# A change to a kernel

A Trainium2 kernel in Tile for eight cores. Each change is traced through the code before it is run; then its result is given, and at the end why.

## The inputs

From the reference program:

~~~python
D_MODEL = 1024
BATCH = 1
SEQ = 1024
DEPTH = 2
HEAD_DIM = 64
N_MIX_HEADS = D_MODEL // HEAD_DIM
HEADS_A = (3 * N_MIX_HEADS) // 8
HEADS_B = (3 * N_MIX_HEADS) // 8
HEADS_C = N_MIX_HEADS - HEADS_A - HEADS_B
Q_LORA = D_MODEL // 4
KV_LORA = D_MODEL // 8
QK_NOPE = HEAD_DIM
QK_ROPE = HEAD_DIM // 2
V_DIM_A = HEAD_DIM
DILATED_PAIRS = ((128, 1), (512, 4), (2048, 16))
GRID_W = 64
NA_ROWS = 8
NA_COLS = 16
NA_QCOLS = 16
NA_KCOLS = 2 * NA_COLS
D_FF = 4 * D_MODEL
ROPE_THETA = 10000.0
Q_BLOCK = 128
NORM_EPS = 1e-6
NEG_INF = -1e30
COLS_A = Q_LORA + KV_LORA + QK_ROPE
COLS_B = 3 * HEADS_B * HEAD_DIM
COLS_C = 3 * HEADS_C * HEAD_DIM
IN_COLS = COLS_A + COLS_B + COLS_C
WIDTH_A = HEADS_A * V_DIM_A
WIDTH_B = HEADS_B * HEAD_DIM
WIDTH_C = HEADS_C * HEAD_DIM
MIX_WIDTH = WIDTH_A + WIDTH_B + WIDTH_C
kernel_name = "hybrid_mla_dilated_natten_encoder"
_drawn_inputs = setup_float32
def setup_float32(seed: int = 0) -> dict:
    key = jax.random.key(0)
    ks = jax.random.split(key, 16)
    def normal(k, shape, scale):
        return jax.random.normal(k, shape, dtype=jnp.float32) * scale
    def gain(k, shape):
        return 1.0 + 0.02 * jax.random.normal(k, shape, dtype=jnp.float32)
    return {
        "x": normal(ks[0], (BATCH, SEQ, D_MODEL), 1.0),
        "g_mix": gain(ks[1], (DEPTH, D_MODEL)),
        "w_in": normal(ks[2], (DEPTH, D_MODEL, IN_COLS), D_MODEL ** -0.5),
        "q_norm": gain(ks[3], (DEPTH, Q_LORA)),
        "w_uq": normal(ks[4], (DEPTH, Q_LORA, HEADS_A * (QK_NOPE + QK_ROPE)), Q_LORA ** -0.5),
        "kv_norm": gain(ks[5], (DEPTH, KV_LORA)),
        "w_ukv": normal(ks[6], (DEPTH, KV_LORA, HEADS_A * (QK_NOPE + V_DIM_A)), KV_LORA ** -0.5),
        "rpb": normal(ks[7], (DEPTH, HEADS_C, 2 * NA_ROWS - 1, 2 * NA_COLS - 1), 0.1),
        "out_norm_a": gain(ks[8], (DEPTH, WIDTH_A)),
        "out_norm_b": gain(ks[9], (DEPTH, WIDTH_B)),
        "out_norm_c": gain(ks[10], (DEPTH, WIDTH_C)),
        "w_out": normal(ks[11], (DEPTH, MIX_WIDTH, D_MODEL), MIX_WIDTH ** -0.5),
        "g_mlp": gain(ks[12], (DEPTH, D_MODEL)),
        "w_mlp_in": normal(ks[13], (DEPTH, D_MODEL, D_FF), D_MODEL ** -0.5),
        "w_mlp_out": normal(ks[14], (DEPTH, D_FF, D_MODEL), D_FF ** -0.5),
        "g_final": gain(ks[15], (D_MODEL,)),
    }
def setup_float32(seed=0):
    import zlib
    import numpy as np
    out = dict(_drawn_inputs(seed))
    spreads = {}
    factors = {'q_norm': 6.867,
     'kv_norm': 3.184,
     'out_norm_a': 5.173,
     'out_norm_b': 5.138,
     'out_norm_c': 5.828,
     'g_mlp': 3.05,
     'g_final': 2.871}
    for name, (base, spread) in spreads.items():
        noise = np.random.default_rng([zlib.crc32(name.encode()), seed]).standard_normal(out[name].shape)
        drawn = base * np.exp(spread * noise) if base else spread * noise
        out[name] = jnp.asarray(drawn.astype(out[name].dtype))
    for name, factor in factors.items():
        out[name] = (out[name] * factor).astype(out[name].dtype)
    return out
def setup_inputs():
    return {k: jnp.asarray(v).astype(jnp.bfloat16) for k, v in setup_float32(0).items()}
~~~

## The kernel

This version passes the check below.

~~~python
import numpy as np
import ml_dtypes
import concourse.bass as bass
from concourse import mybir
F32 = mybir.dt.float32
F16 = mybir.dt.float16
BF = mybir.dt.bfloat16
AF = mybir.ActivationFunctionType
OP = mybir.AluOpType
AX = mybir.AxisListType
NEG = -1e30
GROUPS = [list(range(8))]
ALL = ("core_a", "core_b", "hbm")
def input_shard_spec():
    return {
        "x": (None, ALL, None),
        "w_mlp_in": (None, None, ALL),
        "w_mlp_out": (None, ALL, None),
    }
def _tables():
    t = np.arange(1024)
    cnt = np.zeros((1024, 1024))
    for w, d in ((128, 1), (512, 4), (2048, 16)):
        cnt += ((t[:, None] % d) == (t[None] % d)) & (np.abs(t[:, None] // d - t[None] // d) <= w // (2 * d))
    mb = np.where(cnt > 0, np.log(np.maximum(cnt, 1)), NEG)
    r, c = t // 64, t % 64
    rs, cs = np.clip(r - 4, 0, 8), np.clip(c - 8, 0, 48)
    kr = 2 * np.clip(t // 128 - 2, 0, 3)[:, None, None] + np.arange(10)[None, :, None]
    kc = np.arange(64)[None, None, :]
    e = lambda v: v[:, None, None]
    ok = (kr >= e(rs)) & (kr < e(rs) + 8) & (kc >= e(cs)) & (kc < e(cs) + 16)
    mc = np.where(ok, 0.0, NEG).reshape(1024, 640)
    cols = []
    for half, scales in ((16, (96 ** -0.5, 1.0)), (32, (0.125, 1.0))):
        ang = t[:, None] * (10000.0 ** (-np.arange(half) / half))[None]
        for s in scales:
            cols += [np.cos(ang) * s, np.sin(ang) * s, -np.sin(ang) * s]
    rope = np.concatenate(cols, 1).astype(np.float32)
    zz = np.zeros((64, 127))
    for u in range(31):
        zz[u, 78 - u] = 1
        zz[32 + u, 78 - u] = 1
    bf = ml_dtypes.bfloat16
    return mb.astype(bf), mc.astype(bf), rope, zz.astype(bf)
def kernel(tc, ins, outs):
    nc = tc.nc
    out = outs[0]
    mb_np, mc_np, rope_np, zz_np = _tables()
    mb_d = nc.inline_tensor(mb_np, name="mb_tab")
    mc_d = nc.inline_tensor(mc_np, name="mc_tab")
    rope_d = nc.inline_tensor(rope_np, name="rope_tab")
    zz_d = nc.inline_tensor(zz_np, name="zz_tab")
    id_d = nc.inline_tensor(np.eye(128).astype(ml_dtypes.bfloat16), name="id_tab")
    pid = nc.sync.partition_id()
    pid_s = nc.scalar.partition_id()
    pid_v = nc.vector.partition_id()
    def first_block(p):
        return (p + 5) // 8 + (p + 4) // 8 + (p + 3) // 8
    win_t = first_block(nc.tensor.partition_id())
    win_g = first_block(nc.gpsimd.partition_id())
    slot_v = nc.s_assert_within(9 + 2 * first_block(pid_v) - 2 * pid_v, 1, 9)
    with tc.sbuf_pool(name="const", bufs=1) as cp, tc.sbuf_pool(name="wts", bufs=1) as wp, \
            tc.sbuf_pool(name="work", bufs=1) as sp, tc.sbuf_pool(name="work2", bufs=2) as sp2, \
            tc.psum_pool(name="pbig", bufs=3) as pb, tc.psum_pool(name="psm", bufs=1) as ps, tc.psum_pool(name="pacc", bufs=1) as pacc:
        def big(dt=F32, shape=(128, 1024), name="big"):
            return pb.tile(list(shape), dt, name=name, tag="big")
        def sm(dt=F32, shape=(128, 512), name="sm"):
            return ps.tile(list(shape), dt, name=name, tag="sm")
        def acc():
            return pacc.tile([128, 512], F32, name="acc", tag="acc")
        x_bf = sp2.tile([128, 1024], BF, name="x_bf", tag="hn")
        nc.sync.dma_start(out=x_bf[:], in_=ins["x"][0])
        gain_bf = cp.tile([54, 128], BF, name="gain_bf")
        row = 0
        gains = {}
        for nm, n in (("g_mix", 8), ("q_norm", 2), ("kv_norm", 1), ("out_norm_a", 3), ("out_norm_b", 3), ("out_norm_c", 2), ("g_mlp", 8)):
            gains[nm] = (row, n)
            nc.scalar.dma_start(out=gain_bf[row:row + 2 * n, :], in_=ins[nm].rearrange("l (c p) -> (l c) p", p=128))
            row += 2 * n
        ident_b = cp.tile([128, 128], BF, name="ident_b")
        nc.scalar.dma_start(out=ident_b[:], in_=id_d[:, :])
        rope_t = cp.tile([128, 288], F32, name="rope_t")
        nc.sync.dma_start(out=rope_t[:], in_=rope_d[bass.ds(pid * 128, 128), :])
        W = {}
        def load_wi(l, nms, gate=None):
            wi = ins["w_in"][l]
            src = {"A": (0, 416), "Bk": (800, 384), "Bv": (1184, 384), "Bq": (416, 384),
                   "Ck": (1824, 256), "Cv": (2080, 256), "Cq": (1568, 256)}
            for nm in nms:
                if nm == "uq":
                    t = wp.tile([128, 2, 576], BF, name="w_uq")
                    ap = ins["w_uq"][l].rearrange("(c p) n -> p c n", p=128)
                elif nm == "ukv":
                    t = wp.tile([128, 1, 768], BF, name="w_ukv")
                    ap = ins["w_ukv"][l].rearrange("(c p) n -> p c n", p=128)
                else:
                    c0, n = src[nm]
                    t = wp.tile([128, 8, n], BF, name="w_" + nm)
                    ap = wi[:, c0:c0 + n].rearrange("(c p) n -> p c n", p=128)
                W[nm] = t
                touch(t[0:1, 0, 0:1], gate)
                nc.sync.dma_start(out=t[:], in_=ap)
        def touch(dst, gate):
            if gate is not None:
                nc.gpsimd.tensor_copy(dst, gate)
        def load_rest(l, gate):
            W["o"] = wp.tile([128, 8, 1024], BF, name="w_o")
            W["m1"] = wp.tile([128, 8, 512], BF, name="w_m1")
            W["m2"] = wp.tile([128, 4, 1024], BF, name="w_m2")
            for h in range(2):
                touch(W["o"][0:1, 4 * h, 0:1], gate)
                nc.sync.dma_start(out=W["o"][:, 4 * h:4 * h + 4, :], in_=ins["w_out"][l, 512 * h:512 * h + 512].rearrange("(c p) n -> p c n", p=128))
            for h in range(2):
                touch(W["m1"][0:1, 4 * h, 0:1], gate)
                nc.sync.dma_start(out=W["m1"][:, 4 * h:4 * h + 4, :], in_=ins["w_mlp_in"][l, 512 * h:512 * h + 512].rearrange("(c p) n -> p c n", p=128))
            for h in range(2):
                touch(W["m2"][0:1, 2 * h, 0:1], gate)
                nc.sync.dma_start(out=W["m2"][:, 2 * h:2 * h + 2, :], in_=ins["w_mlp_out"][l, 256 * h:256 * h + 256].rearrange("(c p) n -> p c n", p=128))
        load_wi(0, ["Bk", "Bv", "A", "ukv", "Bq", "uq"])
        zz = cp.tile([64, 127], BF, name="zz")
        nc.scalar.dma_start(out=zz[:], in_=zz_d[:, :])
        rpb_sb = cp.tile([60, 2, 31], BF, name="rpb_sb")
        nc.scalar.dma_start(out=rpb_sb[:], in_=ins["rpb"].rearrange("l h r u -> (h r) l u"))
        mb = cp.tile([128, 1024], BF, name="mb")
        maskc = cp.tile([128, 10, 64], BF, name="maskc")
        nc.scalar.dma_start(out=maskc[:], in_=mc_d[bass.ds(pid_s * 128, 128), :].rearrange("p (r c) -> p r c", c=64))
        gfin = cp.tile([128, 1024], BF, name="gfin")
        ident = cp.tile([128, 128], F16, name="ident")
        nc.vector.tensor_copy(ident[:], ident_b[:])
        mhalf = cp.tile([128, 1], F32, name="mhalf")
        nc.gpsimd.memset(mhalf[:], -0.5)
        gain_ps = sm(BF, (128, 54))
        nc.tensor.transpose(gain_ps[:], gain_bf[:], ident_b[0:54, 0:54])
        gain = cp.tile([128, 54], F32, name="gain")
        nc.vector.tensor_copy(gain[:], gain_ps[:])
        def gcol(nm, l):
            r0, n = gains[nm]
            return gain[:, r0 + l * n:r0 + (l + 1) * n]
        x_sb = sp.tile([128, 1024], F32, name="x_sb")
        nc.scalar.copy(x_sb[:], x_bf[:])
        locA = sp.tile([128, 1158], F16, name="locA")
        nc.gpsimd.memset(locA[:], 1.0)
        locB = sp.tile([128, 768], F16, name="locB")
        locC = sp.tile([128, 512], F16, name="locC")
        mc = cp.tile([128, 4, 10, 64], BF, name="mc")
        rpt = cp.tile([64, 4, 10], BF, name="rpt")
        rpf = cp.tile([64, 4, 20], BF, name="rpf")
        nc.vector.memset(rpf[:], 0.0)
        def rstd_of(ss, n, w=1):
            t = sp2.tile([128, w], F32, name="rs_t")
            nc.gpsimd.tensor_scalar(t[:], ss, 1.0 / n, 1e-6, op0=OP.mult, op1=OP.add)
            r = sp2.tile([128, w], F32, name="rs_r")
            nc.gpsimd.tensor_tensor(r[:], t[:], mhalf[:].broadcast_to([128, w]), op=OP.pow)
            return r
        junk = sp.tile([128, 1024], BF, name="junk")
        def normed_T(src, gname, l, dst, after=None):
            ss = sp2.tile([128, 1], F32, name="ss")
            nc.scalar.activation(junk[:], src[:], AF.Square, accum_out=ss[:])
            r = rstd_of(ss[:], 1024)
            hn = sp2.tile([128, 1024], F16, name="hn", tag="hn")
            nc.vector.tensor_scalar(hn[:, 0:512], src[:, 0:512], r[:], None, op0=OP.mult)
            nc.scalar.activation(hn[:, 512:1024], src[:, 512:1024], AF.Copy, scale=r[:])
            for t in range(2):
                tp = big(F16, (128, 4, 128))
                for j in range(4):
                    c = 4 * t + j
                    nc.tensor.transpose(tp[:, j, :], hn[:, 128 * c:128 * c + 128], ident[:])
                g = gcol(gname, l)[:, 4 * t:4 * t + 4]
                nc.vector.tensor_tensor(dst[:, 4 * t:4 * t + 4, :], tp[:], g.unsqueeze(2).broadcast_to([128, 4, 128]), op=OP.mult)
                if after is not None:
                    after(t)
        def bias_tables(l):
            tr = sm(BF, (31, 60))
            nc.tensor.transpose(tr[:], rpb_sb[:, l, :], ident_b[0:60, 0:60])
            trv = tr[:].rearrange("u (h r) -> u h r", h=4)
            nc.vector.tensor_copy(rpf[0:31, :, 2:17], trv)
            nc.vector.tensor_copy(rpf[32:63, :, 3:18], trv)
            nc.vector.tensor_copy(rpt[:], rpf[:, :, bass.ds(slot_v, 10)])
            for c0 in range(0, 64, 8):
                pt = big(F32, (128, 8, 4, 10))
                for j in range(8):
                    c = c0 + j
                    for a in range(2):
                        nc.tensor.matmul(pt[64 * a:64 * a + 64, j, :, :], zz[32 * a:32 * a + 31, 63 - c:127 - c], rpt[32 * a:32 * a + 31], start=(j == 0), stop=True, skip_group_check=True)
                nc.vector.tensor_tensor(mc[:, :, :, c0:c0 + 8], pt[:].rearrange("p c h j -> p h j c"), maskc[:, :, c0:c0 + 8].unsqueeze(1).broadcast_to([128, 4, 10, 8]), op=OP.add)
        def rope(dst, src, nh, half, tab, eng, r=None):
            cs = rope_t[:, tab:tab + half]
            sn = rope_t[:, tab + half:tab + 2 * half]
            sm_ = rope_t[:, tab + 2 * half:tab + 3 * half]
            t1 = sp2.tile([128, nh, 2, half], F32, name="rope1", tag="rope1_%d" % (nh * half), bufs=1)
            t2 = sp2.tile([128, nh, 2, half], F32, name="rope2", tag="rope2_%d" % (nh * half), bufs=1)
            def mul(o, i, a):
                a = a.unsqueeze(1).broadcast_to([128, nh, half])
                if r is None:
                    nc.vector.tensor_tensor(o, i, a, op=OP.mult)
                else:
                    nc.vector.scalar_tensor_tensor(o, i, r, a, op0=OP.mult, op1=OP.mult)
            mul(t1[:, :, 0, :], src[:, :, 0, :], cs)
            mul(t2[:, :, 0, :], src[:, :, 1, :], sm_)
            mul(t1[:, :, 1, :], src[:, :, 1, :], cs)
            mul(t2[:, :, 1, :], src[:, :, 0, :], sn)
            eng.tensor_tensor(dst, t1[:], t2[:], op=OP.add)
        TA_Q, TA_K, TB_Q, TB_K = 0, 48, 96, 192
        bias_tables(0)
        for l in range(2):
            hT = sp.tile([128, 8, 128], F16, name="hT", tag="hT")
            normed_T(x_sb, "g_mix", l, hT)
            def proj(dst, w):
                for c in range(8):
                    nc.tensor.matmul(dst, hT[:, c, :], w[:, c, :], start=(c == 0), stop=(c == 7))
            qTA = sp.tile([128, 6, 128], F16, name="qTA")
            qTB = sp.tile([128, 3, 128], F16, name="qTB")
            qTC = sp.tile([128, 2, 128], F16, name="qTC")
            gatA = sp.tile([128, 8, 1158], F16, name="gatA", tag="gA")
            gatB = sp.tile([128, 8, 768], F16, name="gatB", tag="gB")
            gatC = sp.tile([128, 8, 512], F16, name="gatC", tag="gC")
            gatC24 = gatC[:].rearrange("p b (s f) -> p (b s) f", s=2)
            locCv = locC[:].rearrange("p (s f) -> p s f", s=2)
            def hv(ap, nh, half):
                return ap.rearrange("p (h t f) -> p h t f", h=nh, t=2)
            with tc.collective(replica_groups=GROUPS, shared_outs=[gatA[:], gatB[:], gatC[:]], sems=3) as cc:
                def gather(i, gat, loc):
                    cc.remote_dma_broadcast_einops(gat, loc[:], remote_sem=cc.sems[i], repeat="R p f -> S p R f")
                    cc.wait_inc(cc.sems[i], 16, acquire=[gat])
                def transposes(dst, src, n, w=128):
                    for j in range(n):
                        nc.tensor.transpose(dst[0:w, j, :], src[:, w * j:w * j + w], ident[:])
                pk = big()
                proj(pk[:, 0:384], W["Bk"])
                krB = sp.tile([128, 384], F16, name="krB")
                rope(hv(krB[:], 6, 32), hv(pk[:, 0:384], 6, 32), 6, 32, TB_K, nc.gpsimd)
                pv = big()
                proj(pv[:, 0:384], W["Bv"])
                nc.scalar.copy(locB[:, 384:768], pv[:, 0:384])
                pa = big()
                proj(pa[:, 0:160], W["A"][:, :, 256:416])
                can = sp.tile([128, 384], F16, name="can")
                nc.scalar.copy(can[:, 256:384], pa[:, 0:128])
                ssa = sp2.tile([128, 2], F32, name="ssa")
                nc.scalar.activation(junk[:, 0:128], pa[:, 0:128], AF.Square, accum_out=ssa[:, 1:2])
                rk = rstd_of(ssa[:, 1:2], 128)
                krow = sp.tile([128, 6, 96], F16, name="krow")
                kpe = sp2.tile([128, 32], F16, name="kpe")
                tk = sm(F16, (128, 3, 128))
                transposes(tk, krB, 3)
                nc.vector.tensor_copy(locB[:, 0:384], tk[:].rearrange("p h q -> p (h q)"))
                gather(1, gatB[:], locB)
                if l == 0:
                    touch(mb[0:1, 0:1], locB[0:1, 0:1])
                    nc.sync.dma_start(out=mb[:], in_=mb_d[bass.ds(pid * 128, 128), :])
                    load_wi(0, ["Ck", "Cv", "Cq"], locB[0:1, 0:1])
                rope(kpe[:].rearrange("p (a t f) -> p a t f", a=1, t=2), pa[:, 128:160].rearrange("p (a t f) -> p a t f", a=1, t=2), 1, 16, TA_K, nc.vector)
                nc.gpsimd.tensor_copy(krow[:, :, 64:96], kpe[:].unsqueeze(1).broadcast_to([128, 6, 32]))
                caT = sp.tile([128, 3, 128], F16, name="caT")
                tpa = big(F16, (128, 1, 128))
                transposes(tpa, can[:, 256:384], 1)
                nc.scalar.activation(caT[:, 2, :], tpa[:, 0, :], AF.Copy, scale=gcol("kv_norm", l))
                pq = big()
                proj(pq[:, 0:384], W["Bq"])
                kv = big()
                for t in range(2):
                    nc.tensor.matmul(kv[:, 512 * t:512 * t + 384], caT[:, 2, :], W["ukv"][:, 0, 384 * t:384 * t + 384], start=True, stop=True)
                kvv = kv[:].rearrange("p (t f) -> p t f", t=2)[:, :, 0:384].rearrange("p t (h d) -> p t h d", d=128)
                nc.vector.tensor_scalar(krow[:].rearrange("p (t h) d -> p t h d", t=2)[:, :, :, 0:64], kvv[:, :, :, 0:64], rk[:], None, op0=OP.mult)
                nc.scalar.activation(locA[:, 768:1158].rearrange("p (t h d) -> p t h d", t=2, d=65)[:, :, :, 0:64], kvv[:, :, :, 64:128], AF.Copy, scale=rk[:])
                krq = sp.tile([128, 384], F16, name="qrB")
                rope(hv(krq[:], 6, 32), hv(pq[:, 0:384], 6, 32), 6, 32, TB_Q, nc.gpsimd)
                paq = big()
                proj(paq[:, 0:256], W["A"][:, :, 0:256])
                nc.scalar.copy(can[:, 0:256], paq[:, 0:256])
                nc.scalar.activation(junk[:, 0:256], paq[:, 0:256], AF.Square, accum_out=ssa[:, 0:1])
                tpk = sm(F16, (128, 6, 128))
                transposes(tpk, krow[:].rearrange("p h d -> p (h d)"), 6, 96)
                nc.vector.tensor_copy(locA[0:96, 0:768], tpk[0:96, :, :].rearrange("p h q -> p (h q)"))
                gather(0, gatA[:], locA)
                rq = rstd_of(ssa[:, 0:1], 256)
                tpa = big(F16, (128, 2, 128))
                transposes(tpa, can[:, 0:256], 2)
                for j in range(2):
                    nc.scalar.activation(caT[:, j, :], tpa[:, j, :], AF.Copy, scale=gcol("q_norm", l)[:, j:j + 1])
                pk = big()
                proj(pk[:, 0:256], W["Ck"])
                krC = sp.tile([128, 256], F16, name="krC")
                nc.scalar.copy(krC[:], pk[:, 0:256])
                tq = sm(F16, (128, 3, 128))
                transposes(tq, krq, 3)
                nc.vector.tensor_copy(qTB[:], tq[:])
                pv = big()
                proj(pv[:, 0:256], W["Cv"])
                nc.vector.tensor_copy(locCv[:, :, 128:256], pv[:, 0:256].rearrange("p (s f) -> p s f", s=2))
                tk = sm(F16, (128, 2, 128))
                transposes(tk, krC, 2)
                nc.vector.tensor_copy(locCv[:, :, 0:128].rearrange("p s (i f) -> p s i f", i=2), tk[:].rearrange("p i (s f) -> p s i f", s=2))
                gather(2, gatC[:], locC)
                qa = big()
                for t in range(2):
                    for c in range(2):
                        nc.tensor.matmul(qa[:, 512 * t:512 * t + 288], caT[:, c, :], W["uq"][:, c, 288 * t:288 * t + 288], start=(c == 0), stop=(c == 1))
                rqs = sp2.tile([128, 1], F32, name="rqs")
                nc.gpsimd.tensor_scalar(rqs[:], rq[:], float(96 ** -0.5), None, op0=OP.mult)
                qrow = sp.tile([128, 6, 96], F16, name="qrow")
                for t in range(2):
                    qv = qa[:, 512 * t:512 * t + 288].rearrange("p (h d) -> p h d", d=96)
                    nc.scalar.activation(qrow[:, 3 * t:3 * t + 3, 0:64], qv[:, :, 0:64], AF.Copy, scale=rqs[:])
                    rope(qrow[:, 3 * t:3 * t + 3, 64:96].rearrange("p h (t f) -> p h t f", t=2), qv[:, :, 64:96].rearrange("p h (t f) -> p h t f", t=2), 3, 16, TA_Q, nc.gpsimd, rq[:])
                pq = big()
                proj(pq[:, 0:256], W["Cq"])
                qrC = sp.tile([128, 256], F16, name="qrC")
                nc.scalar.mul(qrC[:], pq[:, 0:256], 0.125)
                tpq = sm(F16, (128, 6, 128))
                transposes(tpq, qrow[:].rearrange("p h d -> p (h d)"), 6, 96)
                nc.vector.tensor_copy(qTA[0:96, :, :], tpq[0:96, :, :])
                tq = big(F16, (128, 2, 128))
                transposes(tq, qrC, 2)
                nc.vector.tensor_copy(qTC[:], tq[:])
            if l == 0:
                touch(gfin[0:1, 0:1], locC[0:1, 0:1])
                nc.sync.dma_start(out=gfin[:], in_=ins["g_final"].rearrange("(o n) -> o n", o=1).broadcast_to([128, 1024]))
            kwin = sp.tile([128, 10, 128], F16, name="kwin", tag="hT")
            nc.gpsimd.tensor_copy(kwin[:], gatC24[:, bass.ds(2 * win_g, 10), 0:128])
            o_all = sp.tile([128, 1024], F32, name="o_all")
            mixT = sp.tile([128, 8, 128], F16, name="mixT")
            oacc = {}
            rsum = {}
            def div(nm, c0, h0, n, den):
                d = 65 if nm == "A" else 64
                o = oacc[nm]
                rc = sp2.tile([128, n], F32, name="rc", tag="rc", bufs=2)
                nc.vector.reciprocal(rc[:], den)
                nc.vector.tensor_tensor(o_all[:, c0:c0 + 64 * n].rearrange("p (h d) -> p h d", d=64), o[:, 0:d * n].rearrange("p (h d) -> p h d", d=d)[:, :, 0:64], rc[:].unsqueeze(2).broadcast_to([128, n, 64]), op=OP.mult)
            def norm_stages(nm, c0, n):
                st = {}
                def f1():
                    ss = sp2.tile([128, 1], F32, name="ss")
                    nc.scalar.activation(junk[:, 0:128 * n], o_all[:, 128 * c0:128 * (c0 + n)], AF.Square, accum_out=ss[:])
                    st["r"] = rstd_of(ss[:], 128 * n)
                def f2():
                    st["on"] = sp2.tile([128, 128 * n], F16, name="on", tag="on")
                    nc.vector.tensor_scalar(st["on"][:], o_all[:, 128 * c0:128 * (c0 + n)], st["r"][:], None, op0=OP.mult)
                def f3():
                    tp = sm(F16, (128, n, 128))
                    transposes(tp, st["on"], n)
                    nc.vector.tensor_tensor(mixT[:, c0:c0 + n, :], tp[:], gcol(nm, l).unsqueeze(2).broadcast_to([128, n, 128]), op=OP.mult)
                return [f1, f2, f3]
            def unit_A(h):
                st = {}
                def f0():
                    S = big()
                    for t in range(2):
                        nc.tensor.matmul(S[:, 512 * t:512 * t + 512], qTA[0:96, h, :], gatA[0:96, 4 * t:4 * t + 4, 128 * h:128 * h + 128], start=True, stop=True)
                    m = sp2.tile([128, 1], F32, name="m", tag="m", bufs=6)
                    nc.vector.tensor_reduce(m[:], S[:], AX.X, OP.max, negate=True)
                    st["mh"] = sp2.tile([128, 1], F16, name="mh", tag="mh", bufs=4)
                    nc.gpsimd.tensor_copy(st["mh"][:], m[:])
                def f1():
                    mt = sm()
                    nc.tensor.matmul(mt[96:97, 0:128], st["mh"][:], ident[:], start=True, stop=True, tile_position=(0, 96))
                    nc.scalar.copy(qTA[96:97, h, :], mt[96:97, 0:128])
                    T = big()
                    Tv = T[:].rearrange("p (b q) -> p b q", b=8)
                    for j in range(8):
                        nc.tensor.matmul(Tv[:, j, :], gatA[0:97, j, 128 * h:128 * h + 128], qTA[0:97, h, :], start=(j % 4 == 0), stop=(j % 4 == 3), skip_group_check=True)
                    st["P"] = sp2.tile([128, 8, 128], F16, name="P", tag="P", bufs=4)
                    nc.scalar.activation(st["P"][:].rearrange("p b q -> p (b q)"), T[:], AF.Exp)
                def f2():
                    if h == 0:
                        oacc["A"] = acc()
                    o = oacc["A"]
                    for j in range(8):
                        nc.tensor.matmul(o[:, 65 * h:65 * h + 65], st["P"][:, j, :], gatA[:, j, 768 + 65 * h:768 + 65 * h + 65], start=(j == 0), stop=(j == 7), skip_group_check=True)
                    if h == 5:
                        div("A", 0, 0, 6, o[:, 0:390].rearrange("p (h d) -> p h d", d=65)[:, :, 64])
                return [f0, f1, f2] + (norm_stages("out_norm_a", 0, 3) if h == 5 else [])
            def unit_BC(nm, i):
                st = {}
                B = nm == "B"
                nk, nb, nh = (1024, 8, 6) if B else (640, 5, 4)
                qT = qTB if B else qTC
                def f0():
                    S = [big(), big()]
                    w = nk // 2
                    for t in range(2):
                        for a in range(2):
                            lo = 64 * a
                            rhs = gatB[lo:lo + 64, 4 * t:4 * t + 4, 128 * i:128 * i + 128] if B else kwin[lo:lo + 64, 5 * t:5 * t + 5, 64 * i:64 * i + 64]
                            nc.tensor.matmul(S[a][:, 512 * t:512 * t + w], qT[lo:lo + 64, i, :], rhs, start=True, stop=True)
                    st["s"] = []
                    for a in range(2):
                        sx = sp2.tile([128, 2, w], F32, name="sx", tag="sx", bufs=4)
                        m = sp2.tile([128, 1], F32, name="m", tag="m", bufs=6)
                        msk = (mb[:] if B else mc[:, 2 * i + a].rearrange("p r c -> p (r c)")).rearrange("p (t f) -> p t f", t=2)
                        nc.vector.tensor_tensor_reduce(out=sx[:], in0=S[a][:].rearrange("p (t f) -> p t f", t=2)[:, :, 0:w], in1=msk, scale=-1.0, scalar=3e38, op0=OP.add, op1=OP.min, accum_out=m[:])
                        st["s"].append((sx, m))
                def f1():
                    if i == 0:
                        rsum[nm] = sp2.tile([128, 6], F32, name="rsum", tag="rsum", bufs=2)
                    st["PT"] = []
                    tp = big(F16, (128, 2, 8, 128))
                    P = []
                    for a, (sx, m) in enumerate(st["s"]):
                        P.append(sp2.tile([128, nk], F16, name="P", tag="P", bufs=4))
                        nc.scalar.activation(P[a][:], sx[:].rearrange("p t f -> p (t f)"), AF.Exp, bias=m[:], scale=-1.0, accum_out=rsum[nm][:, 2 * i + a:2 * i + a + 1])
                    for a in range(2):
                        for j in range(nb):
                            nc.tensor.transpose(tp[:, a, j, :], P[a][:, 128 * j:128 * j + 128], ident[:])
                        PT = sp2.tile([128, 8, 128], F16, name="PT", tag="PT", bufs=4)
                        (nc.scalar.copy if a else nc.vector.tensor_copy)(PT[:, 0:nb], tp[:, a, 0:nb])
                        st["PT"].append(PT)
                def f2():
                    if i == 0:
                        oacc[nm] = acc()
                    o = oacc[nm]
                    for a, PT in enumerate(st["PT"]):
                        h = 2 * i + a
                        for j in range(nb):
                            rhs = gatB[:, j, 384 + 64 * h:384 + 64 * h + 64] if B else gatC24[:, bass.ds(2 * win_t + 2 * j + h // 2, 1), 128 + 64 * (h % 2):192 + 64 * (h % 2)]
                            nc.tensor.matmul(o[:, 64 * h:64 * h + 64], PT[:, j, :], rhs, start=(j == 0), stop=(j == nb - 1), skip_group_check=True)
                    if h == nh - 1:
                        div(nm, 384 if B else 768, 0, nh, rsum[nm][:, 0:nh])
                last = i == nh // 2 - 1
                return [f0, f1, f2] + ((norm_stages("out_norm_b", 3, 3) if B else norm_stages("out_norm_c", 6, 2)) if last else [])
            units = [unit_BC("B", i) for i in range(3)] + [unit_A(h) for h in range(6)] + [unit_BC("C", i) for i in range(2)]
            for step in range(len(units) + 3):
                for d in range(8):
                    u = step - d
                    if 0 <= u < len(units) and d < len(units[u]) and not (u == len(units) - 1 and d >= 3):
                        units[u][d]()
                if step == 7:
                    load_rest(l, mixT[0:1, 3, 0:1])
            po = [big(), big()]
            for t in range(2):
                for k, c in enumerate((3, 4, 5, 0, 1, 2)):
                    nc.tensor.matmul(po[t][:, 0:512], mixT[:, c, :], W["o"][:, c, 512 * t:512 * t + 512], start=(k == 0), stop=False)
            for f in units[-1][3:]:
                f()
            for t in range(2):
                for c in (6, 7):
                    nc.tensor.matmul(po[t][:, 0:512], mixT[:, c, :], W["o"][:, c, 512 * t:512 * t + 512], start=False, stop=(c == 7))
                nc.vector.tensor_tensor(x_sb[:, 512 * t:512 * t + 512], x_sb[:, 512 * t:512 * t + 512], po[t][:, 0:512], op=OP.add)
            h2T = sp.tile([128, 8, 128], F16, name="h2T")
            hga = sp.tile([128, 2, 8, 4, 128], F16, name="hga", tag="gA")
            hg = [hga[:, t] for t in range(2)]
            yrt = [sp.tile([128, 2, 8, 256], BF, name="yr%d" % t, tag="g" + "BC"[t]) for t in range(2)]
            yr = [yrt[t // 2][:, t % 2] for t in range(4)]
            with tc.collective(replica_groups=GROUPS, shared_outs=[hga[:], yrt[0][:], yrt[1][:]], sems=6) as cc:
                def send(t):
                    cc.remote_dma_broadcast_einops(hg[t].rearrange("p r c q -> p r (c q)"), h2T[:, 4 * t:4 * t + 4, :].rearrange("p c q -> p (c q)"), remote_sem=cc.sems[t], repeat="R p f -> S p R f")
                normed_T(x_sb, "g_mlp", l, h2T, send)
                for t in range(2):
                    cc.wait_inc(cc.sems[t], 16, acquire=[hg[t]])
                if l == 0:
                    bias_tables(1)
                zT = sp.tile([128, 4, 1024], BF, name="zT", tag="zT")
                pz = {}
                def mm1(f, ts):
                    for t in ts:
                        for j in range(4):
                            for u in range(2):
                                nc.tensor.matmul(pz[f][:, 512 * u:512 * u + 512], W["m1"][:, 4 * t + j, 128 * f:128 * f + 128], hg[t][:, 4 * u:4 * u + 4, j, :], start=(t == 0 and j == 0), stop=(t == 1 and j == 3))
                def relu2(f):
                    for u in range(2):
                        rl = sp2.tile([128, 512], F16, name="rl", tag="P", bufs=4)
                        nc.scalar.activation(rl[:], pz[f][:, 512 * u:512 * u + 512], AF.Relu)
                        nc.vector.tensor_tensor(zT[:, f, 512 * u:512 * u + 512], rl[:], rl[:], op=OP.mult)
                for f in range(3):
                    pz[f] = big()
                    mm1(f, [0])
                for f in range(3):
                    mm1(f, [1])
                    relu2(f)
                    if f == 0 and l == 0:
                        load_wi(1, ["Bk", "Bv", "A", "ukv", "Bq", "uq", "Ck", "Cv", "Cq"], zT[0:1, 0, 0:1])
                pz[3] = big()
                mm1(3, [0, 1])
                relu2(3)
                for t in range(4):
                    y = sp2.tile([128, 8, 256], BF, name="y", tag="sx", bufs=4)
                    for R in range(0, 8, 4):
                        py = big(F32, (128, 4, 256))
                        for k in range(4):
                            for f in range(4):
                                nc.tensor.matmul(py[:, k, :], zT[:, f, 128 * (R + k):128 * (R + k) + 128], W["m2"][:, f, 256 * t:256 * t + 256], start=(f == 0), stop=(f == 3))
                        for k in range(0, 4, 2):
                            (nc.scalar.copy if k else nc.vector.tensor_copy)(y[:, R + k:R + k + 2, :], py[:, k:k + 2, :])
                    cc.remote_dma_broadcast_einops(yr[t], y[:], remote_sem=cc.sems[2 + t], rearrange="R p S f -> S p R f")
                    cc.wait_inc(cc.sems[2 + t], 16, acquire=[yr[t]])
            for t in range(4):
                px = big()
                for s in range(8):
                    nc.tensor.matmul(px[:, 0:256], ident_b[:], yr[t][:, s, :], start=(s == 0), stop=(s == 7))
                nc.vector.tensor_tensor(x_sb[:, 256 * t:256 * t + 256], x_sb[:, 256 * t:256 * t + 256], px[:, 0:256], op=OP.add)
        ss = sp2.tile([128, 1], F32, name="ss")
        nc.scalar.activation(junk[:], x_sb[:], AF.Square, accum_out=ss[:])
        r = rstd_of(ss[:], 1024)
        ob = sp.tile([128, 1024], BF, name="ob", tag="zT")
        nc.vector.scalar_tensor_tensor(ob[:], x_sb[:], r[:], gfin[:], op0=OP.mult, op1=OP.mult)
        og = [sp.tile([128, 8, 512], BF, name="og%d" % t, tag="g" + "BC"[t]) for t in range(2)]
        with tc.collective(replica_groups=GROUPS, shared_outs=[og[0][:], og[1][:]], sems=2) as cc:
            for t in range(2):
                cc.remote_dma_broadcast_einops(og[t][:], ob[:, 512 * t:512 * t + 512], remote_sem=cc.sems[t], repeat="R p f -> S p R f")
                cc.wait_inc(cc.sems[t], 16, acquire=[og[t][:]])
        ov = out[0].rearrange("(r p) f -> p r f", p=128)
        for t in range(2):
            nc.sync.dma_start(out=ov[:, :, 512 * t:512 * t + 512], in_=og[t][:])
~~~

## The check

Each version is built for the chip and then run in the instruction-level simulator with its race detector on. The run must end, and the outputs must be finite and agree with the reference within bounds. A version can fail by a data race, a semaphore race, a deadlock, NaN or inf, wrong values, a read of memory that it has not written, or a refusal by the build. The simulator fills memory that was never written with NaN and refuses most reads of bytes that still belong to an earlier tile. Tile gives a tile its slot at its first write; tiles of one tag take their slots in the order in which the code first writes them, while other ready work may be reordered; a deadlock over slots is found when the kernel is built.

## Change 1, to the kernel above

~~~diff
--- before.py
+++ after.py
@@ -52,7 +52,6 @@
     zz_d = nc.inline_tensor(zz_np, name="zz_tab")
     id_d = nc.inline_tensor(np.eye(128).astype(ml_dtypes.bfloat16), name="id_tab")
     pid = nc.sync.partition_id()
-    pid_s = nc.scalar.partition_id()
     pid_v = nc.vector.partition_id()
     def first_block(p):
         return (p + 5) // 8 + (p + 4) // 8 + (p + 3) // 8
@@ -70,17 +69,23 @@
             return pacc.tile([128, 512], F32, name="acc", tag="acc")
         x_bf = sp2.tile([128, 1024], BF, name="x_bf", tag="hn")
         nc.sync.dma_start(out=x_bf[:], in_=ins["x"][0])
+        rope_t = cp.tile([128, 288], F32, name="rope_t")
+        nc.sync.dma_start(out=rope_t[:], in_=rope_d[bass.ds(pid * 128, 128), :])
+        ident_b = cp.tile([128, 128], BF, name="ident_b")
+        nc.scalar.dma_start(out=ident_b[:], in_=id_d[:, :])
+        zz = cp.tile([64, 127], BF, name="zz")
+        nc.scalar.dma_start(out=zz[:], in_=zz_d[:, :])
+        rpb_sb = cp.tile([60, 2, 31], BF, name="rpb_sb")
+        nc.scalar.dma_start(out=rpb_sb[:], in_=ins["rpb"].rearrange("l h r u -> (h r) l u"))
         gain_bf = cp.tile([54, 128], BF, name="gain_bf")
         row = 0
         gains = {}
         for nm, n in (("g_mix", 8), ("q_norm", 2), ("kv_norm", 1), ("out_norm_a", 3), ("out_norm_b", 3), ("out_norm_c", 2), ("g_mlp", 8)):
             gains[nm] = (row, n)
-            nc.scalar.dma_start(out=gain_bf[row:row + 2 * n, :], in_=ins[nm].rearrange("l (c p) -> (l c) p", p=128))
+            nc.gpsimd.dma_start(out=gain_bf[row:row + 2 * n, :], in_=ins[nm].rearrange("l (c p) -> (l c) p", p=128))
             row += 2 * n
-        ident_b = cp.tile([128, 128], BF, name="ident_b")
-        nc.scalar.dma_start(out=ident_b[:], in_=id_d[:, :])
-        rope_t = cp.tile([128, 288], F32, name="rope_t")
-        nc.sync.dma_start(out=rope_t[:], in_=rope_d[bass.ds(pid * 128, 128), :])
+        maskc = cp.tile([128, 10, 64], BF, name="maskc")
+        nc.sync.dma_start(out=maskc[:], in_=mc_d[bass.ds(pid * 128, 128), :].rearrange("p (r c) -> p r c", c=64))
         W = {}
         def load_wi(l, nms, gate=None):
             wi = ins["w_in"][l]
@@ -117,18 +122,10 @@
                 touch(W["m2"][0:1, 2 * h, 0:1], gate)
                 nc.sync.dma_start(out=W["m2"][:, 2 * h:2 * h + 2, :], in_=ins["w_mlp_out"][l, 256 * h:256 * h + 256].rearrange("(c p) n -> p c n", p=128))
         load_wi(0, ["Bk", "Bv", "A", "ukv", "Bq", "uq"])
-        zz = cp.tile([64, 127], BF, name="zz")
-        nc.scalar.dma_start(out=zz[:], in_=zz_d[:, :])
-        rpb_sb = cp.tile([60, 2, 31], BF, name="rpb_sb")
-        nc.scalar.dma_start(out=rpb_sb[:], in_=ins["rpb"].rearrange("l h r u -> (h r) l u"))
         mb = cp.tile([128, 1024], BF, name="mb")
-        maskc = cp.tile([128, 10, 64], BF, name="maskc")
-        nc.scalar.dma_start(out=maskc[:], in_=mc_d[bass.ds(pid_s * 128, 128), :].rearrange("p (r c) -> p r c", c=64))
         gfin = cp.tile([128, 1024], BF, name="gfin")
         ident = cp.tile([128, 128], F16, name="ident")
         nc.vector.tensor_copy(ident[:], ident_b[:])
-        mhalf = cp.tile([128, 1], F32, name="mhalf")
-        nc.gpsimd.memset(mhalf[:], -0.5)
         gain_ps = sm(BF, (128, 54))
         nc.tensor.transpose(gain_ps[:], gain_bf[:], ident_b[0:54, 0:54])
         gain = cp.tile([128, 54], F32, name="gain")
@@ -137,7 +134,7 @@
             r0, n = gains[nm]
             return gain[:, r0 + l * n:r0 + (l + 1) * n]
         x_sb = sp.tile([128, 1024], F32, name="x_sb")
-        nc.scalar.copy(x_sb[:], x_bf[:])
+        nc.gpsimd.tensor_copy(x_sb[:], x_bf[:])
         locA = sp.tile([128, 1158], F16, name="locA")
         nc.gpsimd.memset(locA[:], 1.0)
         locB = sp.tile([128, 768], F16, name="locB")
@@ -146,17 +143,25 @@
         rpt = cp.tile([64, 4, 10], BF, name="rpt")
         rpf = cp.tile([64, 4, 20], BF, name="rpf")
         nc.vector.memset(rpf[:], 0.0)
-        def rstd_of(ss, n, w=1):
-            t = sp2.tile([128, w], F32, name="rs_t")
-            nc.gpsimd.tensor_scalar(t[:], ss, 1.0 / n, 1e-6, op0=OP.mult, op1=OP.add)
-            r = sp2.tile([128, w], F32, name="rs_r")
-            nc.gpsimd.tensor_tensor(r[:], t[:], mhalf[:].broadcast_to([128, w]), op=OP.pow)
+        def rstd_of(ss):
+            r = sp2.tile([128, 1], F32, name="rs_r", bufs=3)
+            nc.gpsimd.tensor_scalar(r[:], ss, 1e-6, -0.5, op0=OP.add, op1=OP.pow)
             return r
         junk = sp.tile([128, 1024], BF, name="junk")
-        def normed_T(src, gname, l, dst, after=None):
-            ss = sp2.tile([128, 1], F32, name="ss")
-            nc.scalar.activation(junk[:], src[:], AF.Square, accum_out=ss[:])
-            r = rstd_of(ss[:], 1024)
+        def meansq(ap, n, acc_out, part=None):
+            w = n if part is None else part
+            nc.scalar.activation(junk[:, 0:w], ap, AF.Square, scale=float(n ** -0.5), accum_out=acc_out)
+        def warm(n, src):
+            t = acc()
+            for _ in range(n):
+                nc.tensor.matmul(t[:], ident_b[:], src, start=True, stop=True)
+        def normed_T(src, gname, l, dst, after=None, ss=None, fill=(0, 0), anchor=None):
+            if ss is None:
+                ss = sp2.tile([128, 1], F32, name="ss")
+                meansq(src[:], 1024, ss[:])
+            if fill[0]:
+                warm(fill[0], anchor)
+            r = rstd_of(ss[:])
             hn = sp2.tile([128, 1024], F16, name="hn", tag="hn")
             nc.vector.tensor_scalar(hn[:, 0:512], src[:, 0:512], r[:], None, op0=OP.mult)
             nc.scalar.activation(hn[:, 512:1024], src[:, 512:1024], AF.Copy, scale=r[:])
@@ -169,6 +174,8 @@
                 nc.vector.tensor_tensor(dst[:, 4 * t:4 * t + 4, :], tp[:], g.unsqueeze(2).broadcast_to([128, 4, 128]), op=OP.mult)
                 if after is not None:
                     after(t)
+            if fill[1]:
+                warm(fill[1], hn[:, 512:1024])
         def bias_tables(l):
             tr = sm(BF, (31, 60))
             nc.tensor.transpose(tr[:], rpb_sb[:, l, :], ident_b[0:60, 0:60])
@@ -201,10 +208,15 @@
             mul(t2[:, :, 1, :], src[:, :, 0, :], sn)
             eng.tensor_tensor(dst, t1[:], t2[:], op=OP.add)
         TA_Q, TA_K, TB_Q, TB_K = 0, 48, 96, 192
+        warm(8, ident_b[:].unsqueeze(1).broadcast_to([128, 4, 128]))
         bias_tables(0)
+        warm(6, x_bf[:, 512:1024])
         for l in range(2):
             hT = sp.tile([128, 8, 128], F16, name="hT", tag="hT")
-            normed_T(x_sb, "g_mix", l, hT)
+            if l == 0:
+                normed_T(x_bf, "g_mix", 0, hT)
+            else:
+                normed_T(x_sb, "g_mix", l, hT, ss=ss_next, fill=(6, 3), anchor=yr[3][:, 6:8, :])
             def proj(dst, w):
                 for c in range(8):
                     nc.tensor.matmul(dst, hT[:, c, :], w[:, c, :], start=(c == 0), stop=(c == 7))
@@ -228,7 +240,7 @@
                 pk = big()
                 proj(pk[:, 0:384], W["Bk"])
                 krB = sp.tile([128, 384], F16, name="krB")
-                rope(hv(krB[:], 6, 32), hv(pk[:, 0:384], 6, 32), 6, 32, TB_K, nc.gpsimd)
+                rope(hv(krB[:], 6, 32), hv(pk[:, 0:384], 6, 32), 6, 32, TB_K, nc.vector)
                 pv = big()
                 proj(pv[:, 0:384], W["Bv"])
                 nc.scalar.copy(locB[:, 384:768], pv[:, 0:384])
@@ -237,8 +249,8 @@
                 can = sp.tile([128, 384], F16, name="can")
                 nc.scalar.copy(can[:, 256:384], pa[:, 0:128])
                 ssa = sp2.tile([128, 2], F32, name="ssa")
-                nc.scalar.activation(junk[:, 0:128], pa[:, 0:128], AF.Square, accum_out=ssa[:, 1:2])
-                rk = rstd_of(ssa[:, 1:2], 128)
+                meansq(pa[:, 0:128], 128, ssa[:, 1:2])
+                rk = rstd_of(ssa[:, 1:2])
                 krow = sp.tile([128, 6, 96], F16, name="krow")
                 kpe = sp2.tile([128, 32], F16, name="kpe")
                 tk = sm(F16, (128, 3, 128))
@@ -250,7 +262,7 @@
                     nc.sync.dma_start(out=mb[:], in_=mb_d[bass.ds(pid * 128, 128), :])
                     load_wi(0, ["Ck", "Cv", "Cq"], locB[0:1, 0:1])
                 rope(kpe[:].rearrange("p (a t f) -> p a t f", a=1, t=2), pa[:, 128:160].rearrange("p (a t f) -> p a t f", a=1, t=2), 1, 16, TA_K, nc.vector)
-                nc.gpsimd.tensor_copy(krow[:, :, 64:96], kpe[:].unsqueeze(1).broadcast_to([128, 6, 32]))
+                nc.vector.tensor_copy(krow[:, :, 64:96], kpe[:].unsqueeze(1).broadcast_to([128, 6, 32]))
                 caT = sp.tile([128, 3, 128], F16, name="caT")
                 tpa = big(F16, (128, 1, 128))
                 transposes(tpa, can[:, 256:384], 1)
@@ -264,16 +276,16 @@
                 nc.vector.tensor_scalar(krow[:].rearrange("p (t h) d -> p t h d", t=2)[:, :, :, 0:64], kvv[:, :, :, 0:64], rk[:], None, op0=OP.mult)
                 nc.scalar.activation(locA[:, 768:1158].rearrange("p (t h d) -> p t h d", t=2, d=65)[:, :, :, 0:64], kvv[:, :, :, 64:128], AF.Copy, scale=rk[:])
                 krq = sp.tile([128, 384], F16, name="qrB")
-                rope(hv(krq[:], 6, 32), hv(pq[:, 0:384], 6, 32), 6, 32, TB_Q, nc.gpsimd)
+                rope(hv(krq[:], 6, 32), hv(pq[:, 0:384], 6, 32), 6, 32, TB_Q, nc.vector)
                 paq = big()
                 proj(paq[:, 0:256], W["A"][:, :, 0:256])
                 nc.scalar.copy(can[:, 0:256], paq[:, 0:256])
-                nc.scalar.activation(junk[:, 0:256], paq[:, 0:256], AF.Square, accum_out=ssa[:, 0:1])
+                meansq(paq[:, 0:256], 256, ssa[:, 0:1])
                 tpk = sm(F16, (128, 6, 128))
                 transposes(tpk, krow[:].rearrange("p h d -> p (h d)"), 6, 96)
                 nc.vector.tensor_copy(locA[0:96, 0:768], tpk[0:96, :, :].rearrange("p h q -> p (h q)"))
                 gather(0, gatA[:], locA)
-                rq = rstd_of(ssa[:, 0:1], 256)
+                rq = rstd_of(ssa[:, 0:1])
                 tpa = big(F16, (128, 2, 128))
                 transposes(tpa, can[:, 0:256], 2)
                 for j in range(2):
@@ -297,12 +309,12 @@
                     for c in range(2):
                         nc.tensor.matmul(qa[:, 512 * t:512 * t + 288], caT[:, c, :], W["uq"][:, c, 288 * t:288 * t + 288], start=(c == 0), stop=(c == 1))
                 rqs = sp2.tile([128, 1], F32, name="rqs")
-                nc.gpsimd.tensor_scalar(rqs[:], rq[:], float(96 ** -0.5), None, op0=OP.mult)
+                nc.vector.tensor_scalar(rqs[:], rq[:], float(96 ** -0.5), None, op0=OP.mult)
                 qrow = sp.tile([128, 6, 96], F16, name="qrow")
                 for t in range(2):
                     qv = qa[:, 512 * t:512 * t + 288].rearrange("p (h d) -> p h d", d=96)
                     nc.scalar.activation(qrow[:, 3 * t:3 * t + 3, 0:64], qv[:, :, 0:64], AF.Copy, scale=rqs[:])
-                    rope(qrow[:, 3 * t:3 * t + 3, 64:96].rearrange("p h (t f) -> p h t f", t=2), qv[:, :, 64:96].rearrange("p h (t f) -> p h t f", t=2), 3, 16, TA_Q, nc.gpsimd, rq[:])
+                    rope(qrow[:, 3 * t:3 * t + 3, 64:96].rearrange("p h (t f) -> p h t f", t=2), qv[:, :, 64:96].rearrange("p h (t f) -> p h t f", t=2), 3, 16, TA_Q, nc.vector, rq[:])
                 pq = big()
                 proj(pq[:, 0:256], W["Cq"])
                 qrC = sp.tile([128, 256], F16, name="qrC")
@@ -332,8 +344,8 @@
                 st = {}
                 def f1():
                     ss = sp2.tile([128, 1], F32, name="ss")
-                    nc.scalar.activation(junk[:, 0:128 * n], o_all[:, 128 * c0:128 * (c0 + n)], AF.Square, accum_out=ss[:])
-                    st["r"] = rstd_of(ss[:], 128 * n)
+                    meansq(o_all[:, 128 * c0:128 * (c0 + n)], 128 * n, ss[:])
+                    st["r"] = rstd_of(ss[:])
                 def f2():
                     st["on"] = sp2.tile([128, 128 * n], F16, name="on", tag="on")
                     nc.vector.tensor_scalar(st["on"][:], o_all[:, 128 * c0:128 * (c0 + n)], st["r"][:], None, op0=OP.mult)
@@ -348,10 +360,8 @@
                     S = big()
                     for t in range(2):
                         nc.tensor.matmul(S[:, 512 * t:512 * t + 512], qTA[0:96, h, :], gatA[0:96, 4 * t:4 * t + 4, 128 * h:128 * h + 128], start=True, stop=True)
-                    m = sp2.tile([128, 1], F32, name="m", tag="m", bufs=6)
-                    nc.vector.tensor_reduce(m[:], S[:], AX.X, OP.max, negate=True)
                     st["mh"] = sp2.tile([128, 1], F16, name="mh", tag="mh", bufs=4)
-                    nc.gpsimd.tensor_copy(st["mh"][:], m[:])
+                    nc.vector.tensor_reduce(st["mh"][:], S[:], AX.X, OP.max, negate=True)
                 def f1():
                     mt = sm()
                     nc.tensor.matmul(mt[96:97, 0:128], st["mh"][:], ident[:], start=True, stop=True, tile_position=(0, 96))
@@ -428,6 +438,7 @@
                 if step == 7:
                     load_rest(l, mixT[0:1, 3, 0:1])
             po = [big(), big()]
+            ss2 = sp2.tile([128, 2], F32, name="ss2")
             for t in range(2):
                 for k, c in enumerate((3, 4, 5, 0, 1, 2)):
                     nc.tensor.matmul(po[t][:, 0:512], mixT[:, c, :], W["o"][:, c, 512 * t:512 * t + 512], start=(k == 0), stop=False)
@@ -437,6 +448,9 @@
                 for c in (6, 7):
                     nc.tensor.matmul(po[t][:, 0:512], mixT[:, c, :], W["o"][:, c, 512 * t:512 * t + 512], start=False, stop=(c == 7))
                 nc.vector.tensor_tensor(x_sb[:, 512 * t:512 * t + 512], x_sb[:, 512 * t:512 * t + 512], po[t][:, 0:512], op=OP.add)
+                meansq(x_sb[:, 512 * t:512 * t + 512], 1024, ss2[:, t:t + 1], 512)
+            ss_out = sp2.tile([128, 1], F32, name="ss")
+            nc.vector.tensor_tensor(ss_out[:], ss2[:, 0:1], ss2[:, 1:2], op=OP.add)
             h2T = sp.tile([128, 8, 128], F16, name="h2T")
             hga = sp.tile([128, 2, 8, 4, 128], F16, name="hga", tag="gA")
             hg = [hga[:, t] for t in range(2)]
@@ -445,7 +459,7 @@
             with tc.collective(replica_groups=GROUPS, shared_outs=[hga[:], yrt[0][:], yrt[1][:]], sems=6) as cc:
                 def send(t):
                     cc.remote_dma_broadcast_einops(hg[t].rearrange("p r c q -> p r (c q)"), h2T[:, 4 * t:4 * t + 4, :].rearrange("p c q -> p (c q)"), remote_sem=cc.sems[t], repeat="R p f -> S p R f")
-                normed_T(x_sb, "g_mlp", l, h2T, send)
+                normed_T(x_sb, "g_mlp", l, h2T, send, ss=ss_out, fill=(7, 0 if l == 0 else 6), anchor=mixT[:, 4:8, :])
                 for t in range(2):
                     cc.wait_inc(cc.sems[t], 16, acquire=[hg[t]])
                 if l == 0:
@@ -484,14 +498,17 @@
                             (nc.scalar.copy if k else nc.vector.tensor_copy)(y[:, R + k:R + k + 2, :], py[:, k:k + 2, :])
                     cc.remote_dma_broadcast_einops(yr[t], y[:], remote_sem=cc.sems[2 + t], rearrange="R p S f -> S p R f")
                     cc.wait_inc(cc.sems[2 + t], 16, acquire=[yr[t]])
+            ss4 = sp2.tile([128, 4], F32, name="ss4")
+            warm(6, y[:, 0:2, :])
             for t in range(4):
                 px = big()
                 for s in range(8):
                     nc.tensor.matmul(px[:, 0:256], ident_b[:], yr[t][:, s, :], start=(s == 0), stop=(s == 7))
                 nc.vector.tensor_tensor(x_sb[:, 256 * t:256 * t + 256], x_sb[:, 256 * t:256 * t + 256], px[:, 0:256], op=OP.add)
-        ss = sp2.tile([128, 1], F32, name="ss")
-        nc.scalar.activation(junk[:], x_sb[:], AF.Square, accum_out=ss[:])
-        r = rstd_of(ss[:], 1024)
+                meansq(x_sb[:, 256 * t:256 * t + 256], 1024, ss4[:, t:t + 1], 256)
+            ss_next = sp2.tile([128, 1], F32, name="ss")
+            nc.vector.tensor_reduce(ss_next[:], ss4[:], AX.X, OP.add)
+        r = rstd_of(ss_next[:])
         ob = sp.tile([128, 1024], BF, name="ob", tag="zT")
         nc.vector.scalar_tensor_tensor(ob[:], x_sb[:], r[:], gfin[:], op0=OP.mult, op1=OP.mult)
         og = [sp.tile([128, 8, 512], BF, name="og%d" % t, tag="g" + "BC"[t]) for t in range(2)]
~~~

### Trace

1. Hunks in diff order.
 - `pid_s` is deleted. The `rope_t`, `ident_b`, `zz` and `rpb_sb` loads move earlier, the seven `gain_bf` loads go to `nc.gpsimd`, and `maskc` goes to `nc.sync` with `pid`.
 - `mhalf` and its memset are deleted. `x_sb` is filled by GpSimd.
 - `rstd_of(ss)` becomes one GpSimd `tensor_scalar` (add, pow) into `rs_r`, bufs=3. `meansq` is new, with `scale=n**-0.5`.
 - `warm` is new: n matmuls into a tile of PSUM tag `acc`. `normed_T` gains `ss`, `fill` and `anchor`.
 - Prologue: `warm(8, ...)`, `warm(6, x_bf[...])`. Layer 0 normalises `x_bf`; layer 1 takes `ss_next` and anchor `yr[3][:, 6:8, :]`.
 - Three rope adds, the `krow` copy and `rqs` move to VectorE. `rk`, `rq` and the `norm_stages` sums use `meansq`.
 - `unit_A` reduces straight into the F16 `mh`; its `m` tile is gone.
 - `ss2`, `ss_out`, `ss4` and `ss_next` are new; warms are added in the MLP norm and before the `px` loop.

2. Deleted names. `pid_s` had one reader, the `maskc` load, which now uses `pid` from `nc.sync.partition_id()` on a sync DMA, so register and queue match. `mhalf` had one reader, the old `rstd_of`. The calls printed after the change are `rstd_of(ss[:])` in `normed_T` and `norm_stages`, the two on `ssa`, and `rstd_of(ss_next[:])`; all take one argument. No dangling name remains.

3. Moved loads. `gain_bf` is [54,128] with row ranges 0:16, 16:20, 20:22, 22:28, 28:34, 34:38, 38:54, covering all 54 rows before the transpose reads them. GpSimd may issue plain DMAs, source and destination are both BF, and the moved destinations are allocated before their loads. `ident_b` is loaded before `ident` and the first warm read it. Closed.

4. Does the new mean square equal the old? ACTIVATE squares `scale*in`, so the accumulator holds the sum of x²/n. For n=1024 the scale is 1/32; for `part=512` it stays 1/32 and two partial sums are added in `ss_out`. For `part=256`, four columns of `ss4` are reduced. Then `(ss + 1e-6) ** -0.5` is the old formula with 1/n moved inside. The slices at 0, 512 and at 0, 256, 512, 768 cover `x_sb`, each read following that slice's residual add. Closed.

5. Is the new `rstd_of` legal? GpSimd reads SBUF: `ss`, `ssa`, `ss_out` and `ss_next` are all SBUF F32. Pow already ran on GpSimd as a `tensor_tensor` op; here it is `op1` of a `tensor_scalar` with immediates. The Trainium skill does not list ALU operations per GpSimd form, so a little build risk stays. `rs_r` lifetimes: `r` of the norm, `rk`, `rq`, then the three mix norms. `rq` is last read by the `rope` calls, long before a fourth later allocation needs its slot. No cycle.

6. Layer 0 with `x_bf`. Tag `hn` has two slots of 2048 bytes. `x_bf` takes the first, and `hn` of layer 0 the second. `x_bf` is read by the GpSimd copy, `warm(6, x_bf[:, 512:1024])`, `meansq` and both halves of the scaling. The next `hn`, in the layer 0 MLP norm, takes the first slot once those readers finish; none of them waits on that later tile. `x_sb` is F32 holding exactly the BF values, so the scaled values match. `x_sb` itself is written by `nc.gpsimd.tensor_copy` before the first residual add. Closed.

7. PSUM and `warm`. Banks: `big` 3×2, `sm` 1, `acc` 1, total 8, unchanged. Each warm matmul writes `t[:]`, 512 F32 columns, one bank. Operand shapes: `ident_b` broadcast [128,4,128], `x_bf` 512 columns, `mixT[:, 4:8, :]` 4×128, `y[:, 0:2, :]` 2×256, `yr[3][:, 6:8, :]` 2×256, `hn` 512: all 512 columns with K=128. A 2-D output with a 3-D moving operand already occurs in the `S` matmuls of `unit_A`, and BF against F16 occurs in `proj`. Neither is new to the builder.

8. Slot order of `acc`, one slot. Writes run: warm(8), warm(6), then layer 0's B, A, C, then warm(7), warm(6 on `y`), then layer 1's warm(6), warm(3), B, A, C, warm(7), warm(6 on `hn`), warm(6 on `y`). Could a warm sit between an accumulator and its reader? B spans the three B units and ends at `div`; the first A write is f2 of unit 3 at step 5, after B's last f2 at step 4. No warm is called in the unit loop. Warm(7) follows C's `div`, which is in the last unit's f2. The warm tiles have no readers, so they release after their matmuls. No cycle.

9. Do warm writes damage accumulation? Each is `start=True, stop=True`, overwriting and leaving bits set across the bank. B's h=0 then begins with `start=(j == 0)`, which by the Trainium skill's PSUM page clears the bank's bits and overwrites. MATMULs write in issue order. Only columns written afterwards are read by `div`. Closed.

10. Are anchors written? For warm(7), chunks 4 and 5 of `mixT` come from B's f3 and 6, 7 from C's f3, called through `units[-1][3:]` before. For warm on `y`, the Python name holds the t=3 tile, all eight rows copied. Its `sx` slot is reused only in the next layer. In layer 1, `yr` still names layer 0's list, and `yr[3]` has been acquired by `cc.wait_inc(cc.sems[5], 16, acquire=[yr[t]])`.

11. Can peers overwrite `yr[3]` during that read? It lies in `gC`, which layer 1's `gatC` takes. `normed_T` comes before `gatC` in the code, so the read is an access to the old tile, and the new tile's slot waits for it, as it already had to for the `px` matmuls. The ordering of shared outputs against remote writes rests on the same release and entry to `tc.collective`. The extra read only lengthens the lifetime; it waits on nothing from layer 1's collective. No race and no cycle follow.

12. `ss_next` crosses the layer edge. Tag `ss` has two slots; layer 1's first new `ss` is B's f1, well after `ss_next` is read. `ss_out` likewise is read at once by `rstd_of`. `ss2` and `ss4` are few-byte tiles. Closed.

13. Engine moves. The rope adds read two F32 SBUF tiles starting at partition 0 and write F16 in SBUF, so the quadrant hazard does not arise. `krow[:, :, 64:96]` and `rqs` read SBUF. The three locations remain tracked accesses with different engines only.

14. `nc.vector.tensor_reduce(st["mh"][:], S[:], AX.X, OP.max, negate=True)`: output is F16 in SBUF, input one PSUM tensor, FP32 inside. Would a low-precision accumulation check object? A maximum sums nothing; rounding occurs once on output, as the old copy did, so the shift has the same value. The builder's check is not printed, so this stays as residual risk. The softmax divides by column 64, cancelling any shift error anyway.

15. Weighing. No stale read, lost order or slot cycle was found. The riskiest new data access is the layer 1 warm on `yr[3]`, closed by the acquiring `wait_inc` and by `gatC` being a later tile of tag `gC`. The remaining doubt is build legality: the F16 max reduction first, then pow inside the GpSimd `tensor_scalar`. The forecast is a pass.

Verdict before the run: it passes the check (chance of passing: 84 in 100).

### Result

The version was refused by the build.

~~~text
AssertionError: tensor_scalar on nc.gpsimd: op0=add and op1=pow must each be one of bypass, add, subtract, mult, max, min, is_equal, is_gt, is_ge, is_le, is_lt, the Pool engine's TENSOR_SCALAR op set (neuron-cc: NCC_IXCG966 "Instruction engine check failed (Pool)"; a bit-vector op pair is a Vector-engine-only form there, NCC_IBIR766). not_equal and the bit-vector ops run on nc.vector.tensor_scalar; divide, pow, mod and abs_max on neither engine's tensor_scalar
~~~

## Trying a fix

The message refuses a `tensor_scalar` on `nc.gpsimd` whose `op0` is add and `op1` is pow. The printed source of that pair is the new `rstd_of`: `nc.gpsimd.tensor_scalar(r[:], ss, 1e-6, -0.5, op0=OP.add, op1=OP.pow)`. The change folded two instructions into this one. Before it, Pool ran a mult/add `tensor_scalar` and then a `tensor_tensor` with pow against `mhalf`, and the build accepted both. Steps 5 and 15 kept the form only as a residual risk. By the message neither engine's `tensor_scalar` takes pow, so moving the line to VectorE would not help. A repair can keep pow in `tensor_tensor`, with -0.5 held in a tile. `meansq` already divides by n, so only the addition of 1e-6 has to precede it. Every printed caller goes through `rstd_of`, and no other printed line uses pow, so one place suffices.

~~~diff
--- before.py
+++ after.py
@@ -144,7 +144,11 @@
         rpf = cp.tile([64, 4, 20], BF, name="rpf")
         nc.vector.memset(rpf[:], 0.0)
+        mhalf = cp.tile([128, 1], F32, name="mhalf")
+        nc.gpsimd.memset(mhalf[:], -0.5)
         def rstd_of(ss):
+            t = sp2.tile([128, 1], F32, name="rs_t")
+            nc.gpsimd.tensor_scalar(t[:], ss, 1e-6, None, op0=OP.add)
             r = sp2.tile([128, 1], F32, name="rs_r", bufs=3)
-            nc.gpsimd.tensor_scalar(r[:], ss, 1e-6, -0.5, op0=OP.add, op1=OP.pow)
+            nc.gpsimd.tensor_tensor(r[:], t[:], mhalf[:], op=OP.pow)
             return r
         junk = sp.tile([128, 1024], BF, name="junk")
~~~

Add is in the listed Pool set, and pow returns to the `tensor_tensor` form that the starting kernel built with. `mhalf` is written before the first `rstd_of` call. `rs_t` is read only by the next instruction, so its two slots cannot form a cycle, and both tiles hold one F32 column. The values stay (ss + 1e-6) to the power -0.5. The remaining risk is a fault that the refusal hid, first of all the F16 output of the max `tensor_reduce`, then the warm matmuls. Chance of passing: 83 in 100.

The patched version passed the check.

The pass confirms that the refused form was the fault and that the F16 max reduction and the `warm` matmuls of the forecast build and run. The patch cures the fault and adds no order beyond its data dependences. It gives up the one-instruction `rstd_of`: `mhalf`, its memset and the second Pool instruction return. The rest of the change stays, and the patched version was not run on a chip.

## Why change 1 failed

The deciding rule is the builder's, stated in the message: the ALU ops allowed depend on the instruction form as well as on the engine, and Pool's `tensor_scalar` has its own short list. Before the change, the old `rstd_of` kept to it: its `tensor_scalar` used only `OP.mult` and `OP.add`, and the power stood in a `tensor_tensor` with the exponent in a tile.

On a chip. The build refuses this version, so no program exists and nothing reaches a chip.

The trace in hindsight. Step 5 went wrong. It reached the line and wrote "Pow already ran on GpSimd as a `tensor_tensor` op; here it is `op1` of a `tensor_scalar` with immediates", then left this as "a little build risk". It let legality in one instruction form stand for another on the same engine. The printed code held a hint: the old `rstd_of` fed the power through a whole `mhalf` tile and its memset, where an immediate exponent would have needed neither.

Step 15 repeated the slip by ranking the F16 `tensor_reduce` above the pow. The patched version keeps that reduction unchanged and passed.

Step 5 also miscounts the slots of `rs_r`: with `bufs=3` it is the third later allocation, not the fourth, that takes the slot of `rq`. That allocation belongs to the mix norms, after the `rope` calls that read `rq`, so no cycle follows.

Step 13 says "three locations" for the rope adds, the `krow` copy and `rqs`, which holds only as a count of kinds. The change moves three rope calls to `nc.vector` plus those two instructions, five sites; the conclusion there is unaffected.

To carry over. When a change folds two instructions into one, check each ALU op against the set allowed for the new instruction form on that engine. `pow` accepted in GpSimd's `tensor_tensor` did not make it legal in its `tensor_scalar`.
